# A change to a kernel

A Trainium2 kernel in Tile. Each change is traced through the code before it is run; then its result is given, and at the end why.

## The inputs

From the reference program:

~~~python
D_MODEL = 2048
BATCH = 1
SEQ = 512
DEPTH = 1
DEC_BATCH = 8
DEC_SEQ = 16
PAST_LEN = 512
CHUNK = 64
QBLOCK = 128
HEAD_DIM = 128
SB_HEADS = 6
BAND_HEADS = 6
MEM_HEADS = 4
SB_WIDTH = SB_HEADS * HEAD_DIM
BAND_WIDTH = BAND_HEADS * HEAD_DIM
MEM_WIDTH = MEM_HEADS * HEAD_DIM
N_MEM = 256
BAND_LEFT_CHUNKS = 8
BAND_ROWS = BAND_LEFT_CHUNKS * CHUNK
MAX_REL = 256
IN_WIDTH = 4 * SB_WIDTH + 4 * BAND_WIDTH + 2 * MEM_WIDTH + 3 * D_MODEL
RMS_EPS = 1e-6
NEG_INF = -1e30
kernel_name = "sandwich_gated_stickbreak_chunkband_stream_step"
_drawn_inputs = setup_inputs
def setup_inputs(seed: int = 0) -> dict:
    key = jax.random.key(seed)
    ks = jax.random.split(key, 24)
    nrm = lambda k, shape, scale: jax.random.normal(k, shape, jnp.float32) * scale
    band_rows = min(BAND_ROWS, PAST_LEN)
    return {
        'x_prompt': nrm(ks[0], (BATCH, SEQ, D_MODEL), 1.0),
        'x_sample': nrm(ks[1], (DEC_BATCH, DEC_SEQ, D_MODEL), 1.0),
        'cache_sb_k': nrm(ks[2], (DEPTH, DEC_BATCH, PAST_LEN, SB_HEADS, HEAD_DIM), 1.0),
        'cache_sb_v': nrm(ks[3], (DEPTH, DEC_BATCH, PAST_LEN, SB_HEADS, HEAD_DIM), 1.0),
        'cache_band_k': nrm(ks[4], (DEPTH, DEC_BATCH, band_rows, BAND_HEADS, HEAD_DIM), 1.0),
        'cache_band_v': nrm(ks[5], (DEPTH, DEC_BATCH, band_rows, BAND_HEADS, HEAD_DIM), 1.0),
        'cache_mem_k': nrm(ks[6], (DEPTH, DEC_BATCH, N_MEM, MEM_HEADS, HEAD_DIM), 1.0),
        'cache_mem_v': nrm(ks[7], (DEPTH, DEC_BATCH, N_MEM, MEM_HEADS, HEAD_DIM), 1.0),
        'mem_prompt': nrm(ks[8], (BATCH, N_MEM, D_MODEL), 1.0),
        'g_pre': 1.0 + nrm(ks[9], (DEPTH, D_MODEL), 0.02),
        'w_in': nrm(ks[10], (DEPTH, D_MODEL, IN_WIDTH), D_MODEL ** -0.5),
        'rel_bias': nrm(ks[11], (DEPTH, BAND_HEADS, 2 * MAX_REL + 1), 0.1),
        'g_mem': 1.0 + nrm(ks[12], (DEPTH, D_MODEL), 0.02),
        'w_mem_kv': nrm(ks[13], (DEPTH, D_MODEL, 2 * MEM_WIDTH), D_MODEL ** -0.5),
        'w_up_sb': nrm(ks[14], (DEPTH, SB_WIDTH, D_MODEL), SB_WIDTH ** -0.5),
        'w_up_band': nrm(ks[15], (DEPTH, BAND_WIDTH, D_MODEL), BAND_WIDTH ** -0.5),
        'w_up_mem': nrm(ks[16], (DEPTH, MEM_WIDTH, D_MODEL), MEM_WIDTH ** -0.5),
        'w_out': nrm(ks[17], (DEPTH, D_MODEL, D_MODEL), D_MODEL ** -0.5),
        'g_post': 1.0 + nrm(ks[18], (DEPTH, D_MODEL), 0.02),
    }
def setup_inputs(seed=0):
    import zlib
    import numpy as np
    out = dict(_drawn_inputs(seed))
    spreads = {}
    factors = {'rel_bias': 4.855, 'g_mem': 2.902, 'g_post': 4.021}
    for name, (base, spread) in spreads.items():
        noise = np.random.default_rng([zlib.crc32(name.encode()), seed]).standard_normal(out[name].shape)
        drawn = base * np.exp(spread * noise) if base else spread * noise
        out[name] = __import__('jax').numpy.asarray(drawn.astype(out[name].dtype))
    for name, factor in factors.items():
        out[name] = (out[name] * factor).astype(out[name].dtype)
    return out
~~~

## The kernel

This version passes the check below. Parts that the changes do not touch are left out, as marked.

~~~python
from contextlib import ExitStack
import concourse.bass as bass
import concourse.tile as tile
from concourse import mybir
from concourse.masks import make_identity
from concourse._compat import with_exitstack
F32 = mybir.dt.float32
F32R = mybir.dt.float32r
AF = mybir.ActivationFunctionType
ALU = mybir.AluOpType
AX = mybir.AxisListType
PSUM = bass.MemoryType.PSUM
DRAM = bass.MemoryType.DRAM
P = 128
D = 2048
KB = D // P
KH = KB // 2
TP = 512
NB = 8
TS = 16
NT = TP + NB * TS
HF = NT // 2
PAST = 512
NMEM = 256
REL = 256
EXT = 656
EPS = 1e-6
NEG = -1e30
SCALE = 128.0 ** -0.5
B = dict(wr=3, wh=4, wl=4, kc=2, kt=4, vc=8, b=2, e=2, raw=1, q=1, k=1, v=1, wt=1)
BESIDE = 24
PACE = 8
FIRST = 4
ORDER = (0, 6, 1, 12, 2, 7, 3, 13, 4, 8, 5, 14, 9, 15, 10, 11)
C_SB, C_BD, C_MM, C_GATE = 0, 3072, 6144, 7168
# ... lines 36 to 43 left out
):
    nc = tc.nc
    PE, ACT, DVE, POOL, SP = nc.tensor, nc.scalar, nc.vector, nc.gpsimd, nc.sync
    KQ = SP
# ... lines 48 to 50 left out
    pw = ctx.enter_context(tc.tile_pool(name="pw", bufs=2))
    const = ctx.enter_context(tc.tile_pool(name="const", bufs=1))
    xs = ExitStack()
    xpool = xs.enter_context(tc.tile_pool(name="xpool", bufs=1, side="right", reuse_waits="tile"))
    dpool = ctx.enter_context(tc.tile_pool(name="dpool", bufs=1, space=DRAM))
    ident = const.tile([P, P], F32, name="ident")
    make_identity(nc, ident)
    msb = const.tile([P, P], F32, name="msb")
    nsb = const.tile([P, P], F32, name="nsb")
    mbd = const.tile([P, P], F32, name="mbd")
    xq = [[None, None], [None, None]]
    for i, j in ((0, 0), (0, 1), (1, 0), (1, 1)):
        xq[i][j] = tuple(xpool.tile([P, KH, HF], F32R, name=f"x{n}{i}{j}") for n in "hl")
    rext_d = dpool.tile([6, EXT], F32, name="rext_d")
    kv_d = dpool.tile([NMEM, 1024], F32, name="kv_d")
    st_d = [dpool.tile([P, TS + 512], F32, name=f"st_d{h}") for h in range(6)]
    keys_d = [dpool.tile([P, NB, (NMEM if i >= 12 else PAST)], F32, name=f"keys_d{i}") for i in range(16)]
    osg_d = [dpool.tile([P, NT], F32, name=f"osg_d{i}") for i in range(16)]
    b12_d = dpool.tile([P, KH, HF], F32, name="b12_d")
    raw_d = [[dpool.tile([P, NT], F32, name=f"raw_d{n}_{h}") if n in (0, 3) or n == 1 and h < 12 else None for h in range(16)]
             for n in range(4)]
    nat_d = [[dpool.tile([NT, P], F32, name=f"nat_d{n}_{h}") for h in range(12)] for n in range(2)]
    sig_d = [dpool.tile([P, NT], F32, name=f"sig_d{i}") for i in range(3 * KB)]
    def ext_ap(h, off, dims):
        t = rext_d[h:h + 1, off:off + 1]
        return bass.AP(tensor=t.tensor, offset=t.offset, ap=dims)
    def rows_of(prompt, sample, t):
        return prompt[t * P:(t + 1) * P] if t < 4 else sample
    def by_stream(ap):
        return ap.rearrange("p (a j i) -> p j a i", a=2, i=TS)
    def by_group(ap):
        return ap.rearrange("p (j a i) -> p j a i", a=2, i=TS)
    def split(hi, lo, src):
        ACT.copy(hi, src)
        DVE.tensor_tensor(lo, src, hi.bitcast(F32), op=ALU.subtract)
    class Slab:
        def __init__(self, tiles, step):
            self.tiles, self.step = tiles, step
        def __getitem__(self, at):
            return self.tiles[at[1] // self.step][:, at[1] % self.step]
    def parts_of(srcs, pool=None, bufs=None):
        hs, ls = [], []
        for src in srcs:
            shape = list(src.shape)
            wh = (pool or pw).tile(shape, F32R, tag="wh", name="wh", bufs=bufs or B["wh"])
            wl = (pool or pw).tile(shape, F32R, tag="wl", name="wl", bufs=bufs or B["wl"])
            split(wh, wl, src)
            hs.append(wh)
            ls.append(wl)
        step = srcs[0].shape[1]
        return Slab(hs, step), Slab(ls, step)
    def load_w(src, shape, pool=None, bufs=None):
        raw = pw.tile(shape, F32, tag="wr", name="wr", bufs=B["wr"])
        SP.dma_start(raw, src)
        step = 512 // shape[2]
        return parts_of([raw[:, k:min(k + step, shape[1])] for k in range(0, shape[1], step)], pool, bufs)
    def rms_scale(ss, pool, tag):
        t = pool.tile([P, 4], F32, tag=tag, name=tag)
        v, s, r, q = (t[:, i:i + 1] for i in range(4))
        DVE.tensor_scalar(v, ss, 1.0 / D, EPS, op0=ALU.mult, op1=ALU.add)
        ACT.activation(s, v, AF.Sqrt)
        DVE.reciprocal(r, s)
        DVE.tensor_tensor(q, r, r, op=ALU.mult)
        DVE.tensor_tensor(q, q, v, op=ALU.mult)
        DVE.tensor_scalar(q, q, -0.5, 1.5, op0=ALU.mult, op1=ALU.add)
        DVE.tensor_tensor(r, r, q, op=ALU.mult)
        return r
    def last_on(engine):
        return next(i for i in reversed(nc.cur_bb.bb.instructions) if i.engine == engine.engine)
    last_mm, back = None, False
    psx = ExitStack()
    ps_acc = psx.enter_context(tc.tile_pool(name="ps_acc", bufs=2, space=PSUM))
    ps_a = psx.enter_context(tc.tile_pool(name="ps_a", bufs=4, space=PSUM))
    def bank(name, own=False):
        return ps_a.tile([P, 512], F32, tag="ps" if own else "pa", name=name, bufs=1 if own else 3)
    def mm3(out, ah, al, bh, bl, start, stop):
        PE.matmul(out, ah, bh, start=start, stop=False)
        PE.matmul(out, ah, bl, start=False, stop=False)
        PE.matmul(out, al, bh, start=False, stop=stop)
# ... lines 130 to 143 left out
    def proj(*args):
        for _ in proj_steps(*args):
            pass
    def x_proj_steps(col, acc):
        nonlocal last_mm, back
        steps, back = proj_steps(w_in, col, KB, x_src, acc, 8, back), False
        for _ in range(KB // 4):
            with tc.issue_after(last_mm or last_on(PE)):
                next(steps)
            last_mm = last_on(PE)
            yield
    def x_src(k):
        h, l = ([xq[k // KH][j][n][:, k % KH] for j in range(2)] for n in range(2))
        return h, l
    def new_acc():
        return ps_acc.tile([P, 2, 512], F32, tag="acc", name="acc")
    def halves(t):
        return t.rearrange("p (s n) -> p s n", s=2)
    with ExitStack() as m0:
        pm = m0.enter_context(tc.tile_pool(name="pm", bufs=1))
        rb = pm.tile([6, 2 * REL + 1], F32, name="rb")
        rext = pm.tile([6, EXT], F32, name="rext")
        def sumsq(xr):
            junk = pm.tile([P, D], F32, tag="junk", name="junk")
            ss = pm.tile([P, 1], F32, tag="ss", name="ss", bufs=2)
            ACT.activation(junk, xr, AF.Square, accum_out=ss)
            return ss
        def raw_rows():
            return pm.tile([P, D], F32, tag="xr", name="xr", bufs=4)
        gm = pm.tile([KB, P], F32, name="gm")
        SP.dma_start(gm, g_mem.rearrange("l (k p) -> (l k) p", p=P))
        grow = pm.tile([1, D], F32, name="grow")
        SP.dma_start(grow, g_pre[0:1, :])
        ones = pm.tile([1, P], F32, name="ones")
        POOL.memset(ones, 1.0)
        mem = [raw_rows() for _ in range(2)]
        def load_mem(q):
            for t in range(2):
                SP.dma_start(mem[t][:, q * 512:(q + 1) * 512], mem_prompt[0, t * P:(t + 1) * P, q * 512:(q + 1) * 512])
# ... lines 183 to 185 left out
        gT = pm.tile([P, KB], F32, name="gT")
        DVE.tensor_copy(gT, tp[:, :KB])
        mh = pm.tile([P, KB, NMEM], F32R, name="mh")
        ml = pm.tile([P, KB, NMEM], F32R, name="ml")
        def mem_blocks(k0):
            tp = bank("tp", k0 % 8 == 6).rearrange("p (k n) -> p k n", k=2)
            for kk in range(2):
                k = k0 + kk
                for t in range(2):
                    PE.transpose(tp[:, kk, t * P:(t + 1) * P], mem[t][:, k * P:(k + 1) * P], ident)
                g = gT[:, k:k + 1]
                ACT.activation(mh[:, k], tp[:, kk], AF.Copy, scale=g)
                DVE.scalar_tensor_tensor(ml[:, k], tp[:, kk], g, mh[:, k].bitcast(F32),
                                         op0=ALU.mult, op1=ALU.subtract)
        mtmp = pm.tile([P, P], F32, tag="junk", name="mtmp")
        POOL.memset(mtmp, 1.0)
        POOL.affine_select(mtmp, mtmp, pattern=[[-TS, NB], [-1, TS]], compare_op=ALU.is_gt,
                           fill=0.0, base=0, channel_multiplier=1)
        POOL.affine_select(mtmp, mtmp, pattern=[[TS, NB], [0, TS]], compare_op=ALU.is_ge,
                           fill=0.0, base=TS - 1, channel_multiplier=-1)
# ... lines 206 to 208 left out
        ntmp = pm.tile([P, P], F32, tag="junk", name="ntmp")
# ... lines 210 to 215 left out
        gbx = pm.tile([P, D], F32, name="gbx")
        mr = []
        def mem_rms():
            for t in range(2):
                mr.append(rms_scale(sumsq(mem[t]), pm, f"rsm{t}"))
        xrs = []
        def load_x(t):
            xrs.append(raw_rows())
            SP.dma_start(xrs[t], rows_of(x_p, x_s, t))
# ... lines 225 to 239 left out
        def load_bias():
            SP.dma_start(rb, rel_bias[0])
            DVE.tensor_copy(rext[:, 0:384], rb[:, 129:513])
            DVE.tensor_copy(rext[:, 384:EXT], rb[:, 512:513].to_broadcast([6, EXT - 384]))
            POOL.dma_start(rext_d, rext)
            for h in range(6):
                POOL.dma_start(st_d[h].rearrange("(b t) n -> b t n", t=TS),
                               ext_ap(h, 112, [[0, NB], [1, TS], [1, TS + 512]]))
        extra = {}
        def spread_g():
            for n in range(4):
                t = bank("gb", n == 3)
                PE.matmul(t, ones, grow[:, n * 512:(n + 1) * 512], start=True, stop=True)
                ACT.copy(gbx[:, n * 512:(n + 1) * 512], t)
        for at, f in (*((0, lambda q=q: load_mem(q)) for q in range(1, 4)), (2, spread_g),
                      *((at, lambda t=t: load_x(t)) for t, at in enumerate((4, 5, 7, 8, 9))), (6, mem_rms),
                      *((at, lambda t=t: norm_x(t)) for t, at in enumerate((5, 6, 8, 9, 10))), (15, load_bias)):
            extra.setdefault(at, []).append(f)
        for cb in range(2):
# ... lines 259 to 271 left out
            kv = pm.tile([P, 2, 512], F32, tag="kv", name="kv")
# ... lines 273 to 276 left out
    stg = ctx.enter_context(tc.tile_pool(name="stg", bufs=3))
    def zero_padded(nkb):
        qm = pa.tile([P, 4, 64], F32, name=f"qm{nkb}")
        wTm = pa.tile([P, nkb, 4, 64], F32, name="wTm")
        for t in (qm, wTm):
            POOL.memset(t, 0.0)
        return qm, wTm
    def masked(t, lead):
        ap = t[:, 0, 0, 0:TS] if lead else t[:, 0, 0:TS]
        part = list(ap.ap[0])
        n = (lead or 1) * 4
        return bass.AP(tensor=ap.tensor, offset=ap.offset, ap=[part, [64, n], [48, 2], [1, TS]])
    def ins_of(x):
        return x.ins if hasattr(x, "ins") else x
    def interleave(*gens):
        gens = list(gens)
        while gens:
            for g in list(gens):
                try:
                    next(g)
                except StopIteration:
                    gens.remove(g)
    def loaded(n, h):
        t = pa.tile([P, NT], F32, tag=f"l{n}", name=f"l{n}")
        SP.dma_start(t, raw_d[n][h])
        return t
    def head_g(h):
        sg = pa.tile([P, NT], F32, tag="sg", name="sg", bufs=2)
        SP.dma_start(sg, raw_d[3][h])
        return sg
    def split_q(t, need_new=True):
        qh = pa.tile([P, TP], F32R, tag="qh", name="qh")
        ql = pa.tile([P, TP], F32R, tag="ql", name="ql")
        split(qh, ql, t[:, :TP])
        qr = None
        if need_new:
            qr = pa.tile([P, P], F32, tag="qr", name="qr")
            ACT.copy(by_group(qr), by_stream(t[:, TP:]))
        DVE.tensor_copy(masked(qm, 0), by_stream(t[:, TP:]))
        return qh, ql, qr
    def split_v(nat):
        vh = pa.tile([P, 4, P], F32R, tag="vh", name="vh")
        vl = pa.tile([P, 4, P], F32R, tag="vl", name="vl")
        n = nat.shape[1]
        split(vh[:, :n], vl[:, :n], nat)
        return vh, vl
    def w_tiles():
        return (pa.tile([P, 1024], F32R, tag="wth", name="wth", bufs=B["wt"]), pa.tile([P, 1024], F32R, tag="wtl", name="wtl", bufs=B["wt"]))
    def causal_prompt(q, k, v, sg, kind, strip):
        qh, ql, kh, kl, vh, vl = *q, *k, *v
        def weights(qb):
# ... lines 328 to 332 left out
            b = pa.tile([P, NT], F32, tag="b", name="b", bufs=B["b"])
            if kind == "sb":
                e = pa.tile([P, NT], F32, tag="e", name="e", bufs=B["e"])
# ... lines 336 to 346 left out
        def tiles(pair):
            w = [t.rearrange("p (k n) -> p k n", n=256) for t in w_tiles()]
            for t in w:
                POOL.memset(t[:, 2 * pair + 1, 0:P].bitcast(F32), 0.0)
            return w
        def turn(w, qb, b):
            tp = bank("tp")
            for kb in range(qb + 1):
                PE.transpose(tp[:, kb * P:(kb + 1) * P], b[:, kb * P:(kb + 1) * P], ident)
            c = slice(qb % 2 * P, (qb % 2 + 1) * P)
            split(w[0][:, :qb + 1, c], w[1][:, :qb + 1, c], tp[:, :(qb + 1) * P].rearrange("p (k n) -> p k n", n=P))
        def values(w, pair):
            o = bank("o")
            nkb = 2 * pair + 2
            for kb in range(nkb):
                mm3(o[:, :256], vh[:, kb], vl[:, kb], w[0][:, kb], w[1][:, kb], kb == 0, kb == nkb - 1)
            c = slice(pair * 256, pair * 256 + 256)
            DVE.tensor_tensor(sg[:, c], o[:, :256], sg[:, c], op=ALU.mult)
# ... lines 365 to 382 left out
    def stick(b, e, n):
        DVE.tensor_tensor_scan(e[:, 0:n][:, ::-1], e[:, 0:n][:, ::-1], e[:, 0:n][:, ::-1], 1.0,
                               op0=ALU.mult, op1=ALU.bypass)
        DVE.tensor_tensor(b[:, 0:n - 1], b[:, 0:n - 1], e[:, 1:n], op=ALU.mult)
    def softmax(p, s, scale=1.0):
        t = pa.tile([P, 3], F32, tag="sm", name="sm", bufs=4)
        DVE.tensor_reduce(t[:, 0:1], s, op=ALU.max, axis=AX.X, negate=True)
        if scale != 1.0:
            DVE.tensor_scalar(t[:, 0:1], t[:, 0:1], scale, None, op0=ALU.mult)
        ACT.activation(p, s, AF.Exp, bias=t[:, 0:1], scale=scale, accum_out=t[:, 1:2])
        DVE.reciprocal(t[:, 2:3], t[:, 1:2])
        DVE.tensor_scalar(p, p, t[:, 2:3], None, op0=ALU.mult)
    def mem_prompt_att(q, k, v, sg):
        qh, ql, kh, kl, vh, vl = *q, *k, *v
        wth, wtl = (t.rearrange("p (k n) -> p k n", n=512) for t in w_tiles())
        def turn(qb, b):
            tp = bank("tp")
            for kb in range(2):
                PE.transpose(tp[:, kb * P:(kb + 1) * P], b[:, kb * P:(kb + 1) * P], ident)
            c = slice(qb * P, (qb + 1) * P)
            split(wth[:, :, c], wtl[:, :, c], tp[:, :NMEM].rearrange("p (k n) -> p k n", n=P))
        for qb in range(4):
# ... lines 405 to 409 left out
            b = pa.tile([P, NT], F32, tag="b", name="b", bufs=B["b"])[:, :NMEM]
# ... lines 411 to 418 left out
    def sample_score(ck, qr, kr, kind, strips, left):
        nc_ = ck.shape[2]
        new = kind != "mm"
        def load_k(b):
            t = pa.tile([P, 32, 32], F32, tag="kc", name="kc", bufs=B["kc"])[:, :2 * nc_ // 32]
            t = t.rearrange("p c i -> p (c i)")
            SP.dma_start(t.rearrange("p (b n) -> p b n", b=2), ck[:, b:b + 2])
            return t
        s = bank("s", True)
        for par in range(2):
            kts = []
            for j in range(0, 4, 2):
                kc = load_k(4 * par + j)
                for h in range(2):
                    kt = pa.tile([P, TP], F32, tag="kt", name="kt", bufs=B["kt"])[:, :nc_]
# ... lines 434 to 436 left out
            def score(j):
                return PE.matmul(s[32 * j:32 * j + 32, :nc_], qm[:, j, par * 32:par * 32 + 32], kts[j],
                                 start=par == 0, stop=par == 1, tile_position=(0, 32 * j))
# ... lines 440 to 443 left out
        at = "b" if kind == "sb" else "e"
        b = pa.tile([P, NT], F32, tag=at, name=at, bufs=B[at])[:, :NT if new else nc_]
# ... lines 446 to 448 left out
        if kind == "sb":
            e = pa.tile([P, NT], F32, tag="e", name="e", bufs=B["e"])
# ... lines 451 to 463 left out
    def sample_out(cv, vn, sg, left, head):
# ... lines 465 to 468 left out
        for b_ in range(NB):
            t = pa.tile([P, 4, P], F32, tag="vc", name="vc", bufs=B["vc"])[:, :nkb]
# ... lines 471 to 477 left out
        if new:
            t2 = bank("t2")
            PE.transpose(t2[:, :P], b[:, TP:], ident)
            wn = pa.tile([P, P], F32, tag="wn", name="wn")
# ... lines 482 to 495 left out
        on = pa.tile([P, P], F32, tag="on", name="on")
# ... lines 497 to 503 left out
    def tokens(t):
        return t.rearrange("l b t h e -> (l b t) h e")
    def causal_head(i):
# ... lines 507 to 510 left out
        if kind == "bd":
            strip = pa.tile([P, 512], F32, tag="strip", name="strip")
            SP.dma_start(strip, ext_ap(h, 0, [[1, P], [1, 512]]))
            st = pa.tile([P, TS + 512], F32, tag="st1", name="st1")
            SP.dma_start(st, st_d[h])
            st2 = pa.tile([P, P], F32, tag="st2", name="st2")
# ... lines 517 to 522 left out
        nat = pa.tile([P, 4, P], F32, tag="nat", name="nat")
        SP.dma_start(nat, nat_d[1][i][:TP].rearrange("(t p) e -> p t e", p=P))
        POOL.dma_start(vp.rearrange("(t p) e -> p t e", p=P), nat)
        vn = pa.tile([P, P], F32, tag="vn", name="vn", bufs=2)
# ... lines 527 to 531 left out
        kh = pa.tile([P, TP], F32R, tag="kh", name="kh")
        kl = pa.tile([P, TP], F32R, tag="kl", name="kl")
# ... lines 534 to 536 left out
        kn = pa.tile([P, P], F32, tag="knT", name="knT")
# ... lines 538 to 542 left out
    def mem_head(h):
        vn = pa.tile([P, 4, P], F32, tag="nat", name="vnm")[:, :2]
        kn = pa.tile([P, NT], F32, tag="l2", name="knm")[:, :NMEM].rearrange("p (t e) -> p t e", t=2)
# ... lines 546 to 552 left out
        qh, ql, _ = split_q(qt, False)
        kh = pa.tile([P, TP], F32R, tag="kh", name="kh")[:, :NMEM]
        kl = pa.tile([P, TP], F32R, tag="kl", name="kl")[:, :NMEM]
# ... lines 556 to 562 left out
    tpool = gs.enter_context(tc.tile_pool(name="tpool", bufs=1, reuse_waits="tile"))
    def operand(n, pool):
        return tuple(pool.tile([P, KH, HF], F32R, name=f"t{c}{n}") for c in "hl")
    def put_sig(i, sig, queue=ACT):
        queue.dma_start(sig_d[i], sig)
    def gate_steps(i, queue=ACT):
        acc = new_acc()
        yield from x_proj_steps(C_GATE + i * P, acc)
        close_gate(i, acc, queue)
    def close_gate(i, acc, queue):
        sig = stg.tile([P, NT], F32, tag="sig", name="sig")
        ACT.activation(halves(sig), acc[:, :, :HF], AF.Sigmoid)
        put_sig(i, sig, queue)
    t2, t1 = operand(2, tpool), operand(1, tpool)
    tpool2 = gs.enter_context(tc.tile_pool(name="tpool2", bufs=1, reuse_waits="tile"))
    t3, t4 = b12, operand(4, tpool2)
    sw = gs.enter_context(tc.tile_pool(name="sw", bufs=1, reuse_waits="tile"))
    def staged(slab):
        if slab:
            return sw.tile([P, 2, HF], F32, tag="wr2", name="r3", bufs=B["wr"])
        return sw.tile([P, 2, HF], F32, tag="rx", name="rx")
    def sums(k):
        r2, r1, r4 = (sw.tile([P, 2, HF], F32, tag="ws", name="rs", bufs=3) for _ in range(3))
        r3 = staged(k < 6)
        ks = slice(k, k + 2)
        for eng, t, q in ((POOL, r4, b21), (DVE, r1, b11), (DVE, r3, b12), (DVE, r2, b22)):
            eng.tensor_tensor(t, q[0][:, ks].bitcast(F32), q[1][:, ks].bitcast(F32), op=ALU.add)
        POOL.dma_start(b12_d[:, ks], r3)
        for t, x, y in ((r1, r3, r1), (r3, r2, r3), (r2, r2, r1), (r4, r4, r2)):
            DVE.tensor_tensor(t, x, y, op=ALU.subtract)
        for t, r in ((t1, r1), (t2, r2), (t4, r4)):
            split(t[0][:, ks], t[1][:, ks], r)
        return lambda: split(t3[0][:, ks], t3[1][:, ks], r3)
    third = []
    for i in range(FIRST):
        for _ in gate_steps(i):
            pass
        third.append(sums(2 * i))
    def load_quads(col, places=(0, 1, 0, 1)):
        raws = []
        for h in range(2):
            for c in range(2):
                pool, n = ((pw, "wr"), (sw, "wr2"))[places[2 * h + c]]
                t = pool.tile([P, 4, 2 * P], F32, tag=n, name=n, bufs=B["wr"])
                r = (h * KH + c * 4) * P
                SP.dma_start(t, w_in[r:r + 4 * P, col:col + 2 * P].rearrange("(k p) c -> p k c", p=P))
                raws.append(t)
        return [[[raws[2 * h + c][:, :, b * P:(b + 1) * P] for c in range(2)] for h in range(2)] for b in range(2)]
    def pieces(t):
        return [t[:, 4 * c:4 * c + 4] for c in range(2)]
    def block_pair(col, put, first=False, last=False):
        (a11, a12), (a21, a22) = load_quads(col, (0, 0, 0, 1) if first else (0, 1, 0, 1))
        def comb(eng, a, b, op):
            t = sw.tile([P, KH, P], F32, tag="ws", name="ws", bufs=3)
            for c, o in enumerate(pieces(t)):
                eng.tensor_tensor(o, a[c], b[c], op=op)
            return pieces(t)
        def product(bank_, w, x, first):
            wh, wl = parts_of(w)
            for k in range(KH):
                for n, (a, b) in enumerate(((wh, x[0]), (wh, x[1]), (wl, x[0]))):
                    PE.matmul(bank_, a[:, k], b[:, k], start=first and k == 0 and n == 0, stop=k == KH - 1 and n == 2,
                              skip_group_check=not first)
        def half(own=False):
            return bank("q", own)[:, :HF]
        o0, o1 = (stg.tile([P, NT], F32, tag="sig", name="sig") for _ in range(2))
        lo, hi = slice(0, HF), slice(HF, NT)
        def add(t, q):
            DVE.tensor_tensor(t, t, q, op=ALU.add)
        s1 = comb(POOL, a21, a22, ALU.add)
        s2 = comb(POOL, s1, a11, ALU.subtract)
        s3 = comb(POOL, a11, a21, ALU.subtract)
        qa, qb = half(), half(True)
# ... lines 636 to 651 left out
        qc = half()
# ... lines 653 to 668 left out
    def put_gate(i):
        def put(n, t, q):
            if q is None:
                ACT.activation(t, t, AF.Sigmoid)
            else:
                ACT.activation(t[:, HF:], t[:, HF:], AF.Sigmoid)
                ACT.activation(t[:, :HF], q, AF.Sigmoid)
            put_sig(i + n, t)
        return put
    def put_raw(n, h):
        def put(b, t, q):
            if q is not None:
                ACT.copy(t[:, :HF], q)
            if n == 3:
                u = sw.tile([P, NT], F32, tag="sl", name="sl")
# ... lines 684 to 686 left out
            if n in (1, 2):
                u = sw.tile([P, NT], F32, tag="sl", name="nl")
# ... lines 689 to 695 left out
    def cut_keys(i, b0, n):
        src, h = ((cache_sb_k, i), (cache_band_k, i - 6), (cache_mem_k, i - 12))[min(i // 6, 2)]
        for a in range(4):
            SP.dma_start(keys_d[i][32 * a:32 * a + 32, b0:b0 + n].rearrange("j b (c i) -> j (b c) i", i=32),
                         src[0, b0:b0 + n, :, h, 32 * a:32 * a + 32].rearrange("b (c j) i -> j (b c) i", j=32))
# ... lines 701 to 704 left out
    cuts = [(i, b, 2) for i in ORDER for b in range(0, NB, 2)]
    for n, (col, put) in enumerate(pairs):
        block_pair(col, put, n == 0, n == len(pairs) - 1)
        with tc.issue_after(last_on(SP)):
            for _ in range(2):
                if n and cuts:
# ... lines 711 to 715 left out
    def fill_steps(done):
        for i in gates[-BESIDE:-1]:
            yield from gate_steps(i, POOL)
        held = new_acc()
        yield from x_proj_steps(C_GATE + gates[-1] * P, held)
        xs.close()
        pm = ctx.enter_context(tc.tile_pool(name="mraw", bufs=1, side="right", reuse_waits="tile"))
        merged = pm.tile([P, KB, NT], F32, name="merged")
        po = br.enter_context(tc.tile_pool(name="osgp", bufs=6, side="right", reuse_waits="tile"))
        def load_o(i):
            r = merged[:, KB - i + 3] if 3 < i < 6 else po.tile([P, NT], F32, tag="or", name="or", bufs=4)
            SP.dma_start(r, osg_d[i])
            hh = po.tile([P, NT], F32R, tag="oh", name="oh")
            ll = po.tile([P, NT], F32R, tag="ol", name="ol")
            split(hh, ll, r)
            return hh, ll
        for n, (w_up, nh, i0, g0) in enumerate(branches):
            parts = []
            for h in range(nh):
                while i0 + h not in done:
                    yield
                parts.append(load_o(i0 + h))
            if n == 0:
                with tc.issue_after(last_on(ACT)):
                    close_gate(gates[-1], held, POOL)
            def o_src(k):
                return [[t[:, j * HF:(j + 1) * HF] for j in range(2)] for t in parts[k]]
            for j in (k + i for k in range(KH) for i in (0, KH)):
                yield from up_steps(w_up, nh, o_src, j, n, merged[:, j], g0, po)
        up_done.extend((merged, po))
    def up_steps(w_up, nh, src, j, n, m, g0, po):
        nonlocal last_mm
        acc = new_acc()
        steps = proj_steps(w_up[0], j * P, nh, src, acc)
        for _ in range((nh + 3) // 4):
            with tc.issue_after(last_mm):
                next(steps)
            last_mm = last_on(PE)
            yield
        sig = stg.tile([P, NT], F32, tag="sig", name="sig")
        SP.dma_start(sig, sig_d[g0 + j])
        if n == 0:
            DVE.tensor_tensor(halves(m), acc[:, :, :HF], halves(sig), op=ALU.mult)
        else:
            DVE.tensor_tensor(halves(sig), acc[:, :, :HF], halves(sig), op=ALU.mult)
            POOL.tensor_tensor(m, m, sig, op=ALU.add)
    up_done = []
    with tc.tile_pool(name="att", bufs=1, reuse_waits="tile") as pa:
# ... lines 764 to 766 left out
        def fill(n=1):
            for _ in range(n):
                next(filler, None)
        for n, h in enumerate(ORDER):
            with tc.issue_after(last_mm or last_on(PE)):
                prompt, score, out = causal_head(h) if h < 12 else mem_head(h - 12)
            fill()
            parts_, due = [rest, prompt, score], 0
            while parts_:
                for g in list(parts_):
                    with tc.issue_after(last_mm or last_on(PE)):
                        if next(g, parts_) is parts_:
                            parts_.remove(g)
# ... lines 780 to 785 left out
        for _ in rest:
            pass
        done.add(ORDER[-1])
        for _ in filler:
            pass
    merged, po = up_done
    pg = ctx.enter_context(tc.tile_pool(name="pg", bufs=1, reuse_waits="tile"))
    bs = ExitStack()
    bt = bs.enter_context(tc.tile_pool(name="bt", bufs=1, reuse_waits="tile"))
    lo, hi = slice(0, HF), slice(HF, NT)
    NK = 3
    u1, u2, u4 = (tuple(bt.tile([P, NK, HF], F32R, name=f"u{c}{n}") for c in "hl") for n in (1, 2, 4))
    heads = []
    def pair_of_heads(m):
        raws = []
        for h in (6 + m, 9 + m):
            r = po.tile([P, NT], F32, tag="or", name="or", bufs=4)
            SP.dma_start(r, osg_d[h])
            pool, n = (bt, 1) if m == 1 else (po, None)
            tags = [f"o{c}{h}" if m == 1 else f"o{c}" for c in "hl"]
            heads.append(tuple(pool.tile([P, NT], F32R, tag=t, name=t, bufs=n) for t in tags))
            raws.append(r)
        (ah, al), (bh, bl) = heads[-2:]
        ra, rb_ = raws
        split(ah[:, lo], al[:, lo], ra[:, lo])
        split(bh, bl, rb_)
        for t, x, y in ((ra[:, lo], ra[:, hi], ra[:, lo]), (ra[:, hi], rb_[:, hi], ra[:, hi]),
                        (rb_[:, hi], rb_[:, hi], ra[:, lo]), (rb_[:, lo], rb_[:, lo], rb_[:, hi])):
            DVE.tensor_tensor(t, x, y, op=ALU.subtract)
        split(u2[0][:, m], u2[1][:, m], rb_[:, hi])
        split(u1[0][:, m], u1[1][:, m], ra[:, lo])
        split(ah[:, hi], al[:, hi], ra[:, hi])
        split(u4[0][:, m], u4[1][:, m], rb_[:, lo])
    for m in range(NK):
        pair_of_heads(m)
    def part(k0, c):
        return tuple([heads[2 * k + k0][n][:, c] for k in range(NK)] for n in range(2))
    def stacked(t):
        return tuple([t[n][:, k] for k in range(NK)] for n in range(2))
    c11, c3, c21, c22 = part(0, lo), part(0, hi), part(1, lo), part(1, hi)
    c1, c2, c4 = stacked(u1), stacked(u2), stacked(u4)
    def up_pair(j):
        raws = []
        for h in range(2):
            t = pw.tile([P, 2, NK, P], F32, tag="wr", name="wr", bufs=B["wr"])
            for b in range(2):
                SP.dma_start(t[:, b], w_up_band[0][h * NK * P:(h + 1) * NK * P, (j + b * KH) * P:(j + b * KH + 1) * P]
                             .rearrange("(k p) c -> p k c", p=P))
            raws.append(t)
        (a11, a12), (a21, a22) = ([raws[h][:, b] for h in range(2)] for b in range(2))
        sig = [stg.tile([P, NT], F32, tag="sig", name="sig") for _ in range(2)]
        for b in range(2):
            SP.dma_start(sig[b], sig_d[KB + j + b * KH])
        o0, o1 = (bt.tile([P, NT], F32, tag=f"o{b}", name=f"o{b}") for b in range(2))
        def comb(n, a, b, op):
            t = bt.tile([P, NK, P], F32, tag=f"s{n}", name=f"s{n}")
            POOL.tensor_tensor(t, a, b, op=op)
            return t
        def product(bank_, w, x, first):
            wh, wl = parts_of([w])
            for k in range(NK):
                for n, (a, b) in enumerate(((wh, x[0]), (wh, x[1]), (wl, x[0]))):
                    PE.matmul(bank_, a[:, k], b[k], start=first and k == 0 and n == 0, stop=k == NK - 1 and n == 2,
                              skip_group_check=not first)
        def half(own=False):
            return bank("q", own)[:, :HF]
        def add(t, q):
            DVE.tensor_tensor(t, t, q, op=ALU.add)
        s1 = comb(1, a21, a22, ALU.add)
        s2 = comb(2, s1, a11, ALU.subtract)
        s3 = comb(3, a11, a21, ALU.subtract)
        qa, qb = half(), half(True)
        product(qa, a11, c11, True)
        ACT.copy(o0[:, lo], qa)
        product(qb, a12, c21, True)
        add(o0[:, lo], qb)
        product(qa, s2, c2, False)
        ACT.copy(o0[:, hi], qa)
        qc = half()
        product(qc, s1, c1, True)
        ACT.copy(o1[:, hi], qc)
        POOL.tensor_tensor(s2, a12, s2, op=ALU.subtract)
        product(qa, s3, c3, False)
        add(o1[:, hi], qa)
        product(qc, s2, c22, False)
        add(o0[:, hi], qc)
        DVE.tensor_tensor(sig[0], o0, sig[0], op=ALU.mult)
        POOL.tensor_tensor(merged[:, j], merged[:, j], sig[0], op=ALU.add)
        DVE.tensor_tensor(sig[1][:, hi], o1[:, hi], sig[1][:, hi], op=ALU.mult)
        product(qa, a22, c4, False)
        DVE.tensor_tensor(sig[1][:, lo], qa, sig[1][:, lo], op=ALU.mult)
        POOL.tensor_tensor(merged[:, KH + j], merged[:, KH + j], sig[1], op=ALU.add)
    for j in range(KH):
        up_pair(j)
    bs.close()
    (a11, a21), (a12, a22) = ([merged[:, k * KH:(k + 1) * KH, t * 256:(t + 1) * 256] for t in range(2)] for k in range(2))
    ms = merged[:, :, TP:]
    br.close()
    psx.close()
    t1s = ctx.enter_context(tc.tile_pool(name="pt1", bufs=1, reuse_waits="tile"))
    t0s = ExitStack()
    t0p = t0s.enter_context(tc.tile_pool(name="pt0", bufs=1, reuse_waits="tile"))
    py = ctx.enter_context(tc.tile_pool(name="py", bufs=1, side="right", reuse_waits="tile"))
    ps_y = ctx.enter_context(tc.tile_pool(name="ps_y", bufs=1, space=PSUM, reuse_waits="tile"))
    C = 512
    sh, sl = (pg.tile([P, KB, P], F32R, name=f"s{n}") for n in "hl")
    tw = [p.tile([P, KH, C], F32, name="tw") for p in (t0p, t1s)]
    def rows(raw):
        h, l = (pg.tile([P, KH, 256], F32R, tag=f"g{n}", name=f"g{n}", bufs=2) for n in "hl")
        for k in range(0, KH, 2):
            split(h[:, k:k + 2], l[:, k:k + 2], raw[:, k:k + 2])
        return h, l
    def rowsum(out, a, b, op, eng=DVE):
        for k in range(0, KH, 2):
            ks = slice(k, k + 2)
            eng.tensor_tensor(out[:, ks], a[:, ks], b[:, ks], op=op)
    g1h, g1l = (pg.tile([P, KH, 256], F32R, tag=f"g{n}", name=f"g{n}", bufs=2) for n in "hl")
    g5h, g5l = (pg.tile([P, KH, 256], F32R, tag=f"g{n}", name=f"g{n}", bufs=2) for n in "hl")
    for k in range(KH):
        split(g1h[:, k], g1l[:, k], a11[:, k])
        DVE.tensor_tensor(a21[:, k], a21[:, k], a22[:, k], op=ALU.add)
        ACT.activation(g5h[:, k], a21[:, k], AF.Copy, scale=-1.0)
        DVE.scalar_tensor_tensor(g5l[:, k], a21[:, k], -1.0, g5h[:, k].bitcast(F32), op0=ALU.mult, op1=ALU.subtract)
        for i in (k, KH + k):
            split(sh[:, i], sl[:, i], ms[:, i])
    gpb = py.tile([P, D], F32, name="gpb")
    SP.dma_start(gpb, g_post[0:1, :].to_broadcast([P, D]))
    yt = [py.tile([P, D], F32, name=f"yt{t}") for t in range(5)]
    ssq = py.tile([P, 5, 4], F32, name="ssq")
    part = py.tile([P, 5], F32, name="part")
    def w_at(half, g, right, k):
        c = (2 * g + right) * C
        r = (half * KH + k) * P
        return w_o[r:r + 2 * P, c:c + C].rearrange("(k p) c -> p k c", p=P)
    def slab(half, g, right, k):
        t = pw.tile([P, 2, C], F32, tag="wr", name="wr", bufs=B["wr"])
        SP.dma_start(t, w_at(half, g, right, k))
        return t
    def cut(t, *where):
        return parts_of([t[:, n:n + 1] for n in range(2)], *where)
    def cut_q(q):
        wh, wl = ([pw.tile([P, 1, C], F32R, tag=n, name=n, bufs=B[n]) for _ in range(2)] for n in ("wh", "wl"))
        for n in range(2):
            split(*(w[n].rearrange("p k (h c) -> p (k h) c", c=q.shape[3]) for w in (wh, wl)), q[:, n])
        return Slab(wh, 1), Slab(wl, 1)
    def at(g, right):
        return slice((2 * g + right) * C, (2 * g + right + 1) * C)
    def times(acc, gh, gl, c, k0, parts, first, last):
        wh, wl = parts
        for n in range(2):
            k = k0 + n
            mm3(acc, gh[:, k, c], gl[:, k, c], wh[:, n], wl[:, n], first and k % KH == 0, last and k % KH == KH - 1)
    tok = [slice(i * P, (i + 1) * P) for i in range(2)]
    everything = slice(0, P)
    def square(t, cs, src):
        sq = stg.tile([P, NT], F32, tag="sig", name="sq")
        n = cs.start // C
        ACT.activation(sq[:, :C], src, AF.Square, scale=D ** -0.5, accum_out=ssq[:, t, n:n + 1])
    def scale(t, cs, src):
        DVE.scalar_tensor_tensor(yt[t][:, cs], src, -0.5, gpb[:, cs], op0=ALU.mult, op1=ALU.mult)
    owed = []
    def done_at(t, cs):
        owed.append((t, cs))
    def settle(n=20):
        with tc.issue_after(last_on(ACT)), tc.issue_after(last_on(DVE)):
            for t, cs in owed[:n]:
                square(t, cs, yt[t][:, cs])
                scale(t, cs, yt[t][:, cs])
        del owed[:n]
    def add(t, cs, src, other=None):
        DVE.tensor_tensor(yt[t][:, cs], src, yt[t][:, cs] if other is None else other, op=ALU.add)
    ya = [[ps_y.tile([P, C], F32, name=f"ya{g}{i}") for i in range(2)] for g in range(2)]
    def pair_banks():
        return [ps_y.tile([P, C], F32, tag="cc", name="cc", bufs=2) for _ in range(2)]
    def one_bank():
        return ps_y.tile([P, C], F32, tag="cs", name="cs", bufs=2)
    for g in range(2):
        cs1, cs2 = at(g, 0), at(g, 1)
        s = one_bank()
        for k in range(0, KH, 2):
            r = slab(0, g, 0, k)
            with tc.issue_after(last_on(SP)):
                SP.dma_start(tw[g][:, k:k + 2], w_at(0, g, 1, k))
            p = cut(r)
            DVE.tensor_tensor(tw[g][:, k:k + 2], r, tw[g][:, k:k + 2], op=ALU.subtract)
            for i in range(2):
                times(ya[g][i], g1h, g1l, tok[i], k, p, True, True)
            times(s, sh, sl, everything, k, p, True, True)
        for i in range(2):
            ACT.copy(yt[i][:, cs1], ya[g][i])
        for c in (cs1, cs2):
            ACT.copy(yt[4][:, c], s)
    rowsum(a21, a21, a11, ALU.subtract)
    g6 = rows(a21)
    for g in range(2):
        cs1, cs2 = at(g, 0), at(g, 1)
        s, cc = one_bank(), pair_banks()
        for k in range(0, KH, 2):
            p = cut(tw[g][:, k:k + 2])
            POOL.dma_start(tw[g][:, k:k + 2], w_at(1, g, 1, k), accum_op=ALU.add)
            times(s, sh, sl, everything, k, p, True, True)
            for i in range(2):
                times(cc[i], g5h, g5l, tok[i], k, p, True, True)
        for i in range(2):
            ACT.copy(yt[2 + i][:, cs2], cc[i])
        DVE.tensor_tensor(yt[4][:, cs2], yt[4][:, cs2], s, op=ALU.subtract)
    def into(g, gh, gl, k, p, which=(0, 1)):
        wh, wl = p
        for i in which:
            for n in range(2):
                a, b = gh[:, k + n, tok[i]], gl[:, k + n, tok[i]]
                for l, r in ((a, wh), (a, wl), (b, wh)):
                    PE.matmul(ya[g][i], l, r[:, n], start=False, stop=k + n == KH - 1 and r is wh and l is b,
                              skip_group_check=True)
# ... lines 1000 to 1006 left out
    def quarters(ks, cols):
        n = 1024 // (cols.stop - cols.start)
        t = merged[:, ks, cols]
        return [t[:, i:i + n].rearrange("p (k h) c -> p k h c", k=2) for i in range(0, ks.stop - ks.start, n)]
    def fetch(g, n, q):
        for i in range(2):
            with tc.issue_after(last_on(SP)):
                SP.dma_start(q[:, i], w_at(0, g, 1, 2 * n)[:, i].rearrange("p (h c) -> p h c", c=q.shape[3]))
    first, second = slice(0, KH), slice(KH, KB)
    lower, upper = slice(0, 256), slice(256, TP)
    g2 = rows(a12)
    rowsum(a11, a22, a21, ALU.subtract)
    rowsum(a21, a12, a21, ALU.subtract)
    g3 = rows(a21)
    q12 = [quarters(second, lower) + quarters(first, upper), quarters(slice(0, KB), slice(TP, NT)) + quarters(first, lower)]
    for g in range(2):
        s, cc = one_bank(), pair_banks()
        for k in range(0, KH, 2):
            r = slab(1, g, 0, k)
            if not g:
                fetch(0, k // 2, q12[0][k // 2])
            elif k % 4 == 0:
                fetch(1, k // 4, q12[1][k // 4])
            p = cut(r)
            times(s, sh, sl, everything, KH + k, p, True, True)
            for i in range(2):
                times(cc[i], *g2, tok[i], k, p, True, True)
# ... lines 1034 to 1037 left out
        for i in (0, 1, 4):
            done_at(i, at(g, 0))
    g7 = rows(a11)
    for g in range(2):
        s, cc = one_bank(), pair_banks()
        for k in range(0, KH, 2):
            r = slab(1, g, 1, k)
            if not g and k < 4:
                fetch(1, 2 + k // 2, q12[1][2 + k // 2])
            p = cut(r)
            q = q12[g][k // 2]
            DVE.tensor_tensor(q, r.rearrange("p k (h c) -> p k h c", c=q.shape[3]), q, op=ALU.subtract)
            times(s, sh, sl, everything, KH + k, p, True, True)
            for i in range(2):
                times(cc[i], *g3, tok[i], k, p, True, True)
# ... lines 1053 to 1058 left out
    def finish(t):
        n = py.tile([P, 4], F32, tag="n", name="n", bufs=2)
# ... lines 1061 to 1063 left out
        DVE.reciprocal(r, s_)
        DVE.scalar_tensor_tensor(q, r, r, v, op0=ALU.mult, op1=ALU.mult)
        DVE.scalar_tensor_tensor(q, q, -3.0, r, op0=ALU.add, op1=ALU.mult)
        cols = [slice(n * C, (n + 1) * C) for n in range(4)]
        if t in (0, 1, 4):
            if t == 4:
                ACT.activation(yt[t], yt[t], AF.Copy, scale=q)
            else:
                DVE.tensor_scalar(yt[t], yt[t], q, None, op0=ALU.mult)
            POOL.dma_start(yt[t], rows_of(x_p, x_s, t), accum_op=ALU.add)
            return
        for c in cols:
            DVE.scalar_tensor_tensor(yt[t][:, c], yt[t][:, c], q, xres[:, t - 2, c], op0=ALU.mult, op1=ALU.add)
            SP.dma_start(y_p[0, t * P:(t + 1) * P, c], yt[t][:, c])
    def sum_but(t):
        DVE.tensor_tensor(part[:, t:t + 1], ssq[:, t, 0:1], ssq[:, t, 1:2], op=ALU.add)
        DVE.scalar_tensor_tensor(part[:, t:t + 1], part[:, t:t + 1], EPS, ssq[:, t, 3:4], op0=ALU.add, op1=ALU.add)
    def close(t):
        with tc.issue_after(last_on(ACT)), tc.issue_after(last_on(DVE)):
            sum_but(t)
            finish(t)
        if t == 1:
            for i in (4, 0, 1):
                POOL.dma_start(rows_of(y_p[0], y_s.rearrange("b t d -> (b t) d"), i), yt[i])
    xres = merged.rearrange("p k n -> p (k n)")[:, :2 * D].rearrange("p (t d) -> p t d", t=2)
    for g in range(2):
        for k in range(0, KH, 2):
            if g and k == 2:
                g4 = rows(a22)
            into(g, *g7, k, cut_q(q12[g][k // 2]))
            if g:
# ... lines 1095 to 1112 left out
    pl = ctx.enter_context(tc.tile_pool(name="pl", bufs=1, reuse_waits="tile"))
# ... lines 1114 to 1121 left out
_INS = ['x_prompt', 'x_sample', 'cache_sb_k', 'cache_sb_v', 'cache_band_k', 'cache_band_v',
        'cache_mem_k', 'cache_mem_v', 'mem_prompt', 'g_pre', 'w_in', 'rel_bias', 'g_mem',
        'w_mem_kv', 'w_up_sb', 'w_up_band', 'w_up_mem', 'w_out', 'g_post']
_OUTS = [(1, 512, 2048), (8, 16, 2048)] + [(1, 1, 512, 6, 128)] * 4 + [(1, 1, 256, 4, 128)] * 2 \
    + [(1, 8, 16, 6, 128)] * 4
def kernel(**inputs):
# ... lines 1128 to 1132 left out
    for name in _INS:
        a = np.ascontiguousarray(inputs[name])
        arrays[f"in_{name}_dram"] = a
        args.append(nc.dram_tensor(f"in_{name}_dram", a.shape, mybir.dt.from_np(a.dtype), kind="ExternalInput").ap())
    for i, shape in enumerate(_OUTS):
        args.append(nc.dram_tensor(f"out_{i}_dram", shape, F32, kind="ExternalOutput").ap())
# ... lines 1139 to 1143 left out
~~~

## The check

Each version is built for the chip and then run in the instruction-level simulator with its race detector on. The run must end, and the outputs must be finite and agree with the reference within bounds. A version can fail by a data race, a semaphore race, a deadlock, NaN or inf, wrong values, a read of memory that it has not written, or a refusal by the build. The simulator fills memory that was never written with NaN and refuses most reads of bytes that still belong to an earlier tile. Tile gives a tile its slot at its first write; tiles of one tag take their slots in the order in which the code first writes them, while other ready work may be reordered; a deadlock over slots is found when the kernel is built. The race detector takes semaphore waits and drains, with what follows from them, as order. Queue order serves between TensorE's matmuls and transposes, except in the row-tile case below; on another engine it does not order a compute instruction's write after an earlier compute instruction's read, whatever the distance. It also counts as data races, when nothing orders them, two engines on one PSUM bank and 32-partition quadrant, reads included; two matmuls from different row tiles of one tiling mode into one bank and quadrant; and two Pool instructions in which different Q7 cores both read or both write the same 16 partitions, the cores being counted from each operand's start partition. A wait on an engine's compute instruction covers its earlier compute instructions. Most reads of SBUF or PSUM bytes last written under another tensor's name are refused, padding included.

## Change 1, to the kernel above

~~~diff
--- before.py
+++ after.py
@@ -794,16 +794,23 @@
     bt = bs.enter_context(tc.tile_pool(name="bt", bufs=1, reuse_waits="tile"))
     lo, hi = slice(0, HF), slice(HF, NT)
     NK = 3
-    u1, u2, u4 = (tuple(bt.tile([P, NK, HF], F32R, name=f"u{c}{n}") for c in "hl") for n in (1, 2, 4))
+    def cols_of(n, dt=F32R):
+        return bt.tile([P, NK, n], dt, name="u")
+    s1, s3 = cols_of(P, F32), cols_of(P, F32)
+    u4 = cols_of(HF), cols_of(HF)
+    kept = [[bt.tile([P, NT], F32R, name="o") for _ in range(2)]]
+    bt.tile([P, P], F32, name="pad")
+    u1, u2 = ((cols_of(HF), cols_of(HF)) for _ in range(2))
+    s2 = cols_of(P, F32)
+    kept.append([bt.tile([P, NT], F32R, name="o") for _ in range(2)])
+    o0, o1 = bt.tile([P, NT], F32, name="o0"), bt.tile([P, HF], F32, name="o1")
     heads = []
     def pair_of_heads(m):
         raws = []
-        for h in (6 + m, 9 + m):
+        for i, h in enumerate((6 + m, 9 + m)):
             r = po.tile([P, NT], F32, tag="or", name="or", bufs=4)
             SP.dma_start(r, osg_d[h])
-            pool, n = (bt, 1) if m == 1 else (po, None)
-            tags = [f"o{c}{h}" if m == 1 else f"o{c}" for c in "hl"]
-            heads.append(tuple(pool.tile([P, NT], F32R, tag=t, name=t, bufs=n) for t in tags))
+            heads.append(kept[i] if m == 1 else [po.tile([P, NT], F32R, tag=f"o{c}", name="o") for c in "hl"])
             raws.append(r)
         (ah, al), (bh, bl) = heads[-2:]
         ra, rb_ = raws
@@ -836,11 +843,6 @@
         sig = [stg.tile([P, NT], F32, tag="sig", name="sig") for _ in range(2)]
         for b in range(2):
             SP.dma_start(sig[b], sig_d[KB + j + b * KH])
-        o0, o1 = (bt.tile([P, NT], F32, tag=f"o{b}", name=f"o{b}") for b in range(2))
-        def comb(n, a, b, op):
-            t = bt.tile([P, NK, P], F32, tag=f"s{n}", name=f"s{n}")
-            POOL.tensor_tensor(t, a, b, op=op)
-            return t
         def product(bank_, w, x, first):
             wh, wl = parts_of([w])
             for k in range(NK):
@@ -851,9 +853,8 @@
             return bank("q", own)[:, :HF]
         def add(t, q):
             DVE.tensor_tensor(t, t, q, op=ALU.add)
-        s1 = comb(1, a21, a22, ALU.add)
-        s2 = comb(2, s1, a11, ALU.subtract)
-        s3 = comb(3, a11, a21, ALU.subtract)
+        for t, a, b, op in ((s1, a21, a22, ALU.add), (s2, s1, a11, ALU.subtract), (s3, a11, a21, ALU.subtract)):
+            POOL.tensor_tensor(t, a, b, op=op)
         qa, qb = half(), half(True)
         product(qa, a11, c11, True)
         ACT.copy(o0[:, lo], qa)
@@ -863,15 +864,15 @@
         ACT.copy(o0[:, hi], qa)
         qc = half()
         product(qc, s1, c1, True)
-        ACT.copy(o1[:, hi], qc)
+        ACT.copy(o1, qc)
         POOL.tensor_tensor(s2, a12, s2, op=ALU.subtract)
         product(qa, s3, c3, False)
-        add(o1[:, hi], qa)
+        add(o1, qa)
         product(qc, s2, c22, False)
         add(o0[:, hi], qc)
         DVE.tensor_tensor(sig[0], o0, sig[0], op=ALU.mult)
         POOL.tensor_tensor(merged[:, j], merged[:, j], sig[0], op=ALU.add)
-        DVE.tensor_tensor(sig[1][:, hi], o1[:, hi], sig[1][:, hi], op=ALU.mult)
+        DVE.tensor_tensor(sig[1][:, hi], o1, sig[1][:, hi], op=ALU.mult)
         product(qa, a22, c4, False)
         DVE.tensor_tensor(sig[1][:, lo], qa, sig[1][:, lo], op=ALU.mult)
         POOL.tensor_tensor(merged[:, KH + j], merged[:, KH + j], sig[1], op=ALU.add)
@@ -903,13 +904,12 @@
     g5h, g5l = (pg.tile([P, KH, 256], F32R, tag=f"g{n}", name=f"g{n}", bufs=2) for n in "hl")
     for k in range(KH):
         split(g1h[:, k], g1l[:, k], a11[:, k])
+        split(sh[:, k], sl[:, k], ms[:, k])
+    def minus_sum(k):
         DVE.tensor_tensor(a21[:, k], a21[:, k], a22[:, k], op=ALU.add)
         ACT.activation(g5h[:, k], a21[:, k], AF.Copy, scale=-1.0)
         DVE.scalar_tensor_tensor(g5l[:, k], a21[:, k], -1.0, g5h[:, k].bitcast(F32), op0=ALU.mult, op1=ALU.subtract)
-        for i in (k, KH + k):
-            split(sh[:, i], sl[:, i], ms[:, i])
     gpb = py.tile([P, D], F32, name="gpb")
-    SP.dma_start(gpb, g_post[0:1, :].to_broadcast([P, D]))
     yt = [py.tile([P, D], F32, name=f"yt{t}") for t in range(5)]
     ssq = py.tile([P, 5, 4], F32, name="ssq")
     part = py.tile([P, 5], F32, name="part")
@@ -971,11 +971,16 @@
             for i in range(2):
                 times(ya[g][i], g1h, g1l, tok[i], k, p, True, True)
             times(s, sh, sl, everything, k, p, True, True)
+            with tc.issue_after(last_on(DVE)):
+                minus_sum(g * 4 + k // 2)
+        if not g:
+            SP.dma_start(gpb, g_post[0:1, :].to_broadcast([P, D]))
         for i in range(2):
             ACT.copy(yt[i][:, cs1], ya[g][i])
         for c in (cs1, cs2):
             ACT.copy(yt[4][:, c], s)
-    rowsum(a21, a21, a11, ALU.subtract)
+    with tc.issue_after(last_on(DVE)):
+        rowsum(a21, a21, a11, ALU.subtract)
     g6 = rows(a21)
     for g in range(2):
         cs1, cs2 = at(g, 0), at(g, 1)
@@ -986,6 +991,9 @@
             times(s, sh, sl, everything, k, p, True, True)
             for i in range(2):
                 times(cc[i], g5h, g5l, tok[i], k, p, True, True)
+            i = KH + g * 4 + k // 2
+            with tc.issue_after(last_on(DVE)):
+                split(sh[:, i], sl[:, i], ms[:, i])
         for i in range(2):
             ACT.copy(yt[2 + i][:, cs2], cc[i])
         DVE.tensor_tensor(yt[4][:, cs2], yt[4][:, cs2], s, op=ALU.subtract)
~~~

### Trace

1. The diff, hunk by hunk.
- Hunk 1: pool `bt` (`bufs=1`, `reuse_waits="tile"`) now allocates up front. `cols_of` makes `s1`, `s3`, `s2` ([128,3,128] F32) and both halves of `u4`, `u1`, `u2` ([128,3,320] F32R), all with `name="u"` and no tag. `kept` holds four [128,640] F32R tiles with `name="o"` and no tag. It also adds an unused `pad`, `o0` [128,640] and `o1` [128,320]. The heads of `m == 1` take `kept[i]`; the others take `po` tags `oh`/`ol`.
- Hunk 2: removes the per-call `o0`, `o1` and `comb` in `up_pair`.
- Hunk 3: `s1`, `s2`, `s3` are written by Pool into the hoisted tiles.
- Hunk 4: `o1[:, hi]` becomes `o1`.
- Hunk 5: the `a21`/`g5` work moves into `minus_sum(k)`; only `sh`/`sl` rows 0..7 are split here; the `gpb` load is removed.
- Hunk 6: `minus_sum(g*4 + k//2)` goes into the first output loop, `gpb` is loaded at `g == 0`, and `rowsum` is placed under `issue_after`.
- Hunk 7: `sh`/`sl` rows `KH + g*4 + k//2` are split in the second loop.

2. Which slots do the `cols_of` tiles get? The old line gave each tile its own name, `name=f"u{c}{n}"`: uh1, ul1, uh2, ul2, uh4, ul4, so six tags with one slot each. The new helper is `bt.tile([P, NK, n], dt, name="u")`. No `tag` and no `bufs` are given. An untagged tile without `offset=` takes its name as tag, and SBUF or PSUM tiles of one tag that give no `bufs` of their own share the pool's `bufs` slots. The passing code shows this directly: `tp = bank(...)` aside, `tw = [p.tile(..., name="tw") for p in (t0p, t1s)]` places its two same-named tiles in two separate pools, and `yt` uses `name=f"yt{t}"`. With `bt` opened as `bufs=1`, the nine tiles s1, s3, u4h, u4l, u1h, u1l, u2h, u2l, s2 share one slot of 3·320·4 = 3840 bytes per partition.

3. Order of first writes in tag `u`. In `pair_of_heads(0)` the first is `split(u2[0][:, m], u2[1][:, m], rb_[:, hi])`, which expands to:
- `ACT.copy(hi, src)`: first write of u2h, which takes the one slot.
- `DVE.tensor_tensor(lo, src, hi.bitcast(F32), op=ALU.subtract)`: first write of u2l, and in the same instruction a read of u2h.

Can u2l get a slot? It needs the slot that u2h holds. A slot is released only after all accessors of its tile have finished. The accessors of u2h include this very DVE instruction, the writes for m = 1 and m = 2, and the matmuls of `product(qa, s2, c2, False)` for j = 0..7. The instruction waits for a release that depends on the instruction itself. No schedule breaks that cycle.

4. Tag `o` in `bt`. The old tags for `m == 1` were `oh7`, `ol7`, `oh10`, `ol10`, four separate slots. The new `kept` tiles all carry `name="o"`, one slot of 640·4 = 2560 bytes. At m = 1, `split(ah[:, lo], al[:, lo], ra[:, lo])` writes `kept[0][0]` on ACT, then DVE writes `kept[0][1]` while reading `kept[0][0]`. All four tiles are also read in `up_pair(7)` through `c11`, `c3`, `c21`, `c22`. Four live tiles against one slot form a second cycle of the same kind, later in program order than step 3.

5. The `po` heads. The tags `oh` and `ol` are still passed explicitly through `tag=f"o{c}"`, so `name="o"` does not decide the slot, and `po` has `bufs=6`. For m = 0 and m = 2 four tiles per tag are live, as before; four fit in six.

6. The `pad` tile. `bt.tile([P, P], F32, name="pad")` is never written or read. A slot comes at the first write, so by the printed lines it takes none. Whether the builder objects to an untouched tile cannot be read from the code; the Trainium skill does not say.

7. Space in `bt`. With shared tags the pool holds 3840 (`u`) + 2560 (`o`) + 2560 (`o0`) + 1280 (`o1`) + 512 (`pad`) bytes, far below the earlier six `u` slots at 23040 bytes alone. Lack of space does not arise here.

8. Hoisted `s1`..`s3`, `o0`, `o1`, taken apart from the tag. At j = 0 Pool writes s1, then s2 from s1, then s3; `POOL.tensor_tensor(s2, a12, s2, ...)` follows the reads in `parts_of([s2])`. At j = 1..7 the same tiles are rewritten, and Tile tracks write-after-read on a tile's history, so each rewrite waits for the earlier readers. All operands start at partition 0, so each Q7 core keeps to its own 16 partitions. `o1` is [128,320]; `qc` and `qa` are `[:, :HF]`, also 320 wide, and `sig[1][:, hi]` is 320 wide. `ACT.copy(o1, qc)` fills all of it before `add(o1, qa)`. One further conflict from step 2: `s2 = s1 - a11` reads s1 while first writing s2, both in tag `u`.

9. `minus_sum`. The index `g*4 + k//2` gives 0,1,2,3 for g = 0 (k = 0,2,4,6) and 4,5,6,7 for g = 1: each row of `a21` once. The matmuls of the first loop read `g1h`, `g1l`, `sh`, `sl` and the weights, so the later update of `a21` feeds none of them. The matmuls read `g5h`/`g5l` first in the second loop, after all eight calls. `rowsum(a21, a21, a11, subtract)` follows the last call and so sees the sums. In tags `gh`/`gl` (`bufs=2`), g1 is written first, then g5, then g6 after g1's last read in the first loop; two slots suffice.

10. Split of `sh`/`sl`. The first loop reads rows k, k+1 for k in 0..6, i.e. rows 0..7, written in the prologue. The second loop reads rows 0..7 again and writes rows 8..11 (g = 0) and 12..15 (g = 1). Rows `KH + k` are first read in the third printed loop. Its source `ms` is overwritten by `fetch(1, ...)` into `q12[1]`, which comes after the second loop and is ordered as a write after read on `merged`. Lines 1000 to 1006 are left out. The printed reads are all covered.

11. `gpb`. It is loaded after the k loop of g = 0 and read only in `scale`, whose calls are later in the code. The DMA write precedes the read on the same tile.

12. The new `issue_after(last_on(DVE))` edges point at instructions already traced, so they run backward in program order and add no cycle of their own.

13. Weighing. Steps 5 and 7 to 12 close. Steps 3 and 4 give slot cycles that hold on every schedule: the first is `DVE.tensor_tensor(lo, src, hi...)` for `u2` at m = 0, which needs a second slot of tag `u` while reading the tile in the only one. A deadlock over slots is found when the kernel is built, so no simulation would start. A refusal over `pad` or the mixed F32/F32R tiles in one tag is possible but not shown by any printed line, and ranks below. The forecast is a deadlock found by the build.

Verdict before the run: it deadlocks (chance of passing: 4 in 100).

### Result

The version deadlocked.

~~~text
DeadlockException: Deadlock detected!
Tile or_19908 (needed by I-19909, InstDMACopy from kernel.py::812) is waiting for a slot of tag 'or' (without tag= or offset=, a tile's tag is its name) of pool 'osgp' (bufs=4); all of that tag's slots are held by or_19864, or_19868, or_19888, or_19890.
Tile u_19858 (needed by I-19881, InstTensorTensor from kernel.py::85) is waiting for a slot of tag 'u' (without tag= or offset=, a tile's tag is its name) of pool 'bt' (bufs=1); all of that tag's slots are held by u_19857.
Tile o_19853 (needed by I-19893, InstTensorTensor from kernel.py::85) is waiting for a slot of tag 'o' (without tag= or offset=, a tile's tag is its name) of pool 'bt' (bufs=1); all of that tag's slots are held by o_19852.
Tile wr_20054 (needed by I-20055, InstDMACopy from kernel.py::839) is waiting for a slot of tag 'wr' (without tag= or offset=, a tile's tag is its name) of pool 'pw' (bufs=3); all of that tag's slots are held by wr_19932, wr_19935, wr_20051.
Tile sig_20058 (needed by I-20060, InstDMACopy from kernel.py::845) is waiting for a slot of tag 'sig' (without tag= or offset=, a tile's tag is its name) of pool 'stg' (bufs=3); all of that tag's slots are held by sig_19938, sig_19939, sig_20057.
If the tiles on a line above must be live at the same time, raise bufs= for their tag or give some of them another tag.
  line 1147, in kernel: with tile.TileContext(nc, schedule_with_timeline_sim=True) as tc:
~~~

## Trying a fix

Steps 3 and 4 found it: u_19858 waits on u_19857, o_19853 on o_19852, each in the one slot of its tag in bt. The or, wr and sig lines are waits behind these. Each tile live there needs its own tag, since raising bufs= would size the small s tiles to 3840 bytes.

~~~diff
--- before.py
+++ after.py
@@ -795,13 +795,13 @@
     lo, hi = slice(0, HF), slice(HF, NT)
     NK = 3
-    def cols_of(n, dt=F32R):
-        return bt.tile([P, NK, n], dt, name="u")
-    s1, s3 = cols_of(P, F32), cols_of(P, F32)
-    u4 = cols_of(HF), cols_of(HF)
-    kept = [[bt.tile([P, NT], F32R, name="o") for _ in range(2)]]
+    def cols_of(name, n=HF, dt=F32R):
+        return bt.tile([P, NK, n], dt, tag=name, name=name)
+    s1, s3 = cols_of("s1", P, F32), cols_of("s3", P, F32)
+    u4 = cols_of("uh4"), cols_of("ul4")
+    kept = [[bt.tile([P, NT], F32R, tag=f"o{c}7", name=f"o{c}7") for c in "hl"]]
     bt.tile([P, P], F32, name="pad")
-    u1, u2 = ((cols_of(HF), cols_of(HF)) for _ in range(2))
-    s2 = cols_of(P, F32)
-    kept.append([bt.tile([P, NT], F32R, name="o") for _ in range(2)])
+    u1, u2 = ((cols_of(f"uh{n}"), cols_of(f"ul{n}")) for n in (1, 2))
+    s2 = cols_of("s2", P, F32)
+    kept.append([bt.tile([P, NT], F32R, tag=f"o{c}10", name=f"o{c}10") for c in "hl"])
     o0, o1 = bt.tile([P, NT], F32, name="o0"), bt.tile([P, HF], F32, name="o1")
     heads = []
~~~

Every long-lived tile of bt now has a tag and slot of its own, so no first write waits for a tile it reads. The pool needs 23040 + 10240 + 4608 + 3840 + 512 = 42240 bytes per partition, under the 43008 of the passing kernel. The remaining risks are the unwritten pad, the reuse of these bytes by later pools, and the moved splits, which the deadlock kept from being tested. None shows a fault in the printed lines. Chance of passing: 85 in 100.

The patched version passed the check.

The run confirms that separate tags end both slot cycles; the patched version was not run on a chip. The patch cures the fault for the check, adds no order and gives up no part of the change. No printed place is left to mend. "Each tile live there needs its own tag" is too strong: the message also offers a higher `bufs=`, which takes more space in tag `u`, where the small `s` tiles would be sized to 3840 bytes, but not in tag `o`, whose four tiles are of one size. The moved splits and the `pad` passed only together with the rest.

## Why change 1 failed

The message states the rule: "without tag= or offset=, a tile's tag is its name". An SBUF or PSUM pool with `bufs=1` has one slot per tag where the tiles give no `bufs` of their own, so a tile that an instruction reads and another that it first writes must not share such a tag of that pool.

The same `split` calls stand in the passing kernel, protected by `name=f"u{c}{n}"` and the tags `f"o{c}{h}"`.

On a chip. The build stops while the instructions are being ordered, so no program exists and nothing reaches a chip.

The trace in hindsight. Steps 2 and 3 decided it. Step 4's second cycle is confirmed by the message, and the patched version removes both, along with step 8's `s1`/`s2` conflict.

Step 5 holds: four tiles per tag fit in six. `load_o` also uses tags `oh`/`ol`, through names equal to them, but its tiles are read in `up_steps`, and `for _ in filler` runs that out before `pair_of_heads`. The message lists no wait on `oh` or `ol`.

Step 6's doubt is settled: the patched version keeps the unused `pad` and passes. Mixed F32/F32R tiles under one tag were not run separately. Step 10 rested partly on left-out lines; the patched version keeps those edits.

To carry over. When allocations are folded into a helper, check which tiles now share a tag: without `tag=` or `offset=` the name is the tag, so count the tiles live together under each tag against the `bufs` of that tag, starting with any instruction that reads one and first writes another.
